# A change to a kernel

A Trainium2 kernel in raw Bass. Each change is traced through the code before it is run; then its result is given, and at the end why.

## The inputs

From the reference program:

~~~python
D_MODEL = 2048
BATCH = 1
SEQ = 128
DEPTH = 1
DEC_BATCH = 1
DEC_SEQ = 512
PAST_LEN = 128
GRID_W = 64
MIX_WIDTH = D_MODEL
GLA_WIDTH = MIX_WIDTH // 2
POOL_WIDTH = MIX_WIDTH - GLA_WIDTH
GLA_HEADS = 4
GLA_DV = GLA_WIDTH // GLA_HEADS
GLA_DK = GLA_DV // 2
GLA_KEY_WIDTH = GLA_HEADS * GLA_DK
GLA_GATE_RANK = 16
GLA_GATE_TEMP = 16.0
GLA_CHUNK = 64
POOL_WINDOWS = (2, 4, 8, 16)
POOL_GROUPS = len(POOL_WINDOWS)
POOL_GROUP_DIM = POOL_WIDTH // POOL_GROUPS
D_FF = ((8 * D_MODEL + 2) // 3 + 255) // 256 * 256
ALPHA = (2 * DEPTH) ** 0.25
BETA = (8 * DEPTH) ** -0.25
LN_EPS = 1e-5
Q_OFF = 0
K_OFF = Q_OFF + GLA_KEY_WIDTH
V_OFF = K_OFF + GLA_KEY_WIDTH
G_OFF = V_OFF + GLA_WIDTH
AF_OFF = G_OFF + GLA_WIDTH
AB_OFF = AF_OFF + GLA_GATE_RANK
P_OFF = AB_OFF + GLA_GATE_RANK
IN_WIDTH = P_OFF + POOL_WIDTH
kernel_name = 'hymba_gla_pool_dit_step'
_drawn_inputs = setup_inputs
def setup_inputs(seed: int = 0) -> dict:
    key = jax.random.key(seed)
    ks = jax.random.split(key, 22)
    nrm = lambda k, shape, s: jax.random.normal(k, shape, jnp.float32) * s
    return {
        'x_prompt': nrm(ks[0], (BATCH, SEQ, D_MODEL), 1.0),
        'x_sample': nrm(ks[1], (DEC_BATCH, DEC_SEQ, D_MODEL), 1.0),
        'state_gla': nrm(ks[2], (DEPTH, 2, DEC_BATCH, GLA_HEADS, GLA_DK, GLA_DV), 0.5),
        'c': nrm(ks[3], (DEC_BATCH, D_MODEL), 1.0),
        'c_ctx': nrm(ks[4], (D_MODEL,), 1.0),
        'ln_in_g': 1.0 + nrm(ks[5], (D_MODEL,), 0.05),
        'ln_in_b': nrm(ks[6], (D_MODEL,), 0.02),
        'w_ada': nrm(ks[7], (DEPTH, D_MODEL, 6 * D_MODEL), 0.5 * D_MODEL ** -0.5),
        'b_ada': nrm(ks[8], (DEPTH, 6 * D_MODEL), 0.02),
        'w_in': nrm(ks[9], (DEPTH, D_MODEL, IN_WIDTH), D_MODEL ** -0.5),
        'w_a2': nrm(ks[10], (DEPTH, 2, GLA_GATE_RANK, GLA_KEY_WIDTH), GLA_GATE_RANK ** -0.5),
        'b_a': nrm(ks[11], (DEPTH, 2, GLA_KEY_WIDTH), 0.5),
        'gla_norm_g': 1.0 + nrm(ks[12], (DEPTH, GLA_WIDTH), 0.05),
        'w_pool': nrm(ks[13], (DEPTH, POOL_GROUPS, POOL_GROUP_DIM, POOL_GROUP_DIM), POOL_GROUP_DIM ** -0.5),
        'pool_scale': 1.0 + nrm(ks[14], (DEPTH, POOL_WIDTH), 0.1),
        'w_out': nrm(ks[15], (DEPTH, MIX_WIDTH, D_MODEL), BETA * MIX_WIDTH ** -0.5),
        'ln1_g': 1.0 + nrm(ks[16], (DEPTH, D_MODEL), 0.05),
        'ln1_b': nrm(ks[17], (DEPTH, D_MODEL), 0.02),
        'w_gu': nrm(ks[18], (DEPTH, D_MODEL, 2 * D_FF), D_MODEL ** -0.5),
        'w_down': nrm(ks[19], (DEPTH, D_FF, D_MODEL), BETA * D_FF ** -0.5),
        'ln2_g': 1.0 + nrm(ks[20], (DEPTH, D_MODEL), 0.05),
        'ln2_b': nrm(ks[21], (DEPTH, D_MODEL), 0.02),
    }
def setup_inputs(seed=0):
    import zlib
    import numpy as np
    out = dict(_drawn_inputs(seed))
    spreads = {}
    factors = {'state_gla': 8.0,
     'gla_norm_g': 21.546,
     'pool_scale': 5.799,
     'ln1_b': 2.814,
     'ln2_b': 2.772}
    for name, (base, spread) in spreads.items():
        noise = np.random.default_rng([zlib.crc32(name.encode()), seed]).standard_normal(out[name].shape)
        drawn = base * np.exp(spread * noise) if base else spread * noise
        out[name] = __import__('jax').numpy.asarray(drawn.astype(out[name].dtype))
    for name, factor in factors.items():
        out[name] = (out[name] * factor).astype(out[name].dtype)
    return out
~~~

## The kernel

This version passes the check below. Parts that the changes do not touch are left out, as marked.

~~~python
import numpy as np
import concourse.bass as bass
from concourse import mybir
F32 = mybir.dt.float32
F32R = mybir.dt.float32r
U32 = mybir.dt.uint32
ALU = mybir.AluOpType
ACT = mybir.ActivationFunctionType
P = 128
D = 2048
KT = D // P
N_PROMPT, N_SAMPLE = 128, 512
T = N_PROMPT + N_SAMPLE
TT = T // P
HALF = T // 2
GRID_W = 64
ROWS = N_SAMPLE // GRID_W
HEADS, DK, DV = 4, 128, 256
# ... lines 19 to 30 left out
UNIT = 2048
N_IN = 33
N_OUT = 16
SC, SH = 0, 1
# ... lines 35 to 51 left out
KG_ORDER = (2, 3, 0, 1)
C_IDENT, C_TRI, C_ONES, C_IND = 0, 128, 384, 512
C_EPS = 516
# ... lines 55 to 63 left out
C_SUM = C_DEC + NCH
# ... lines 65 to 68 left out
L_PA, L_PB, L_PC, L_POOLED, L_RC, L_WP, L_STAGE = 10496, 11280, 11920, 12560, 13840, 14480, 14992
PAD = 8
PROW = GRID_W + 2 * PAD
PPR = N_PROMPT + 2 * PAD
S_XT, S_X = 0, 10240
# ... lines 74 to 77 left out
DG = 4
N_DG = FB // DG
# ... lines 80 to 86 left out
VER = HK * HALF
# ... lines 88 to 92 left out
N_PLAIN, ITEMS = 8 * PLAIN, 6 * PLAIN
# ... lines 94 to 96 left out
W_OF = (A11, A12, A12, A11, A21, A22, S1)
PLAIN_Q = (A11, A21, A12, A22)
PLAIN_PAIR, PLAIN_HALF = (0, 1, 1, 0), (0, 0, 1, 1)
PLAIN_BANK = ((1, 2), (3, 4), (5, 6), (7, 0))
TURN_V, TURN_S = (0, 6), (7, 5)
# ... lines 102 to 109 left out
LOW = 16384
# ... lines 111 to 114 left out
HIGH = 2560
STEP = 2048
SECTIONS = ((1, SC), (0, SH))
# ... lines 118 to 125 stand in the diff
def make_schedule():
    steps = []
    for n, (kind, h, j, _) in enumerate(PLAN):
# ... lines 129 to 136 left out
        for at, item in ((1, ("wa", h, 0)), (2, ("state", h, 0)), (4, ("gate", h, 0)),
                         (5, ("vT", h, 0)), (6, ("cum", h, 0)), (8, ("score", h, 0)),
                         (9, ("vT", h, 1)), (10, ("outer", h, 0)), (12, ("mix", h, 0)),
                         (12, ("gate", h, 1)), (14, ("state", h, 1)), (14, ("final", h, 0)),
                         (15, ("cum", h, 1)), (17, ("score", h, 1)), (20, ("outer", h, 1)),
                         (23, ("mix", h, 1)), (24, ("final", h, 1)), (25, ("square", h, 0)),
# ... lines 143 to 149 left out
        at = ADA_FROM + i * (ADA_TO - ADA_FROM) // ADA_STEPS
# ... lines 151 to 166 left out
def add_pairs(flat, fills):
    used = [0, 0]
# ... lines 169 to 171 left out
    for kind, a, b in flat:
# ... lines 173 to 185 left out
    for kind, a, b, _ in SCHEDULE:
# ... lines 187 to 192 left out
STAGE_AT = {key: i for i, key in enumerate(STAGE)}
# ... lines 194 to 206 left out
def backbone(nc, x_all, state_gla, w_ada, w_in_b, wa2, w_pool_l, w_out, w_gu_b, w_down, consts,
             vecs, rcnt, rows, y_all, new_state):
    xn_d = nc.dram_tensor("normed_scratch", (TT, P, D), F32, kind="Internal").ap()
    hid_d = nc.dram_tensor("hidden_scratch", (FB, P, T), F32, kind="Internal").ap()
# ... lines 211 to 224 left out
    raw_w = nc.alloc_sbuf_tensor("raw_w", [P, 2, UNIT], F32)
    w_hi = nc.alloc_sbuf_tensor("w_hi", [P, 2, UNIT], F32R)
    w_lo = nc.alloc_sbuf_tensor("w_lo", [P, 2, UNIT], F32R)
    with nc.sbuf_tensor("low", [P, LOW], F32) as low:
        pass
    low_r = nc.alloc_sbuf_tensor("low_r", [P, LOW], F32R)
    high = nc.alloc_sbuf_tensor("high", [P, HIGH], F32)
    ps = nc.alloc_psum_tensor("ps", [P, 8, 512], F32)
    flat_ps = ps[:, :, :].rearrange("p b c -> p (b c)")
    def sem(name):
        return nc.alloc_semaphore(name)
    def cols(c, n):
        return perm[:, c:c + n]
    def lo(c, n):
        return low[:, c:c + n]
# ... lines 240 to 246 stand in the diff
    ones = cols(C_ONES, P)
    vec = lambda off, n: cols(C_VEC + off, n)
    cond_pad = cols(C_COND, 32 * KT).rearrange("p (k c) -> p k c", c=32)
    group_sum = cols(C_SUM, 2)
    mod_col = cols(C_MOD, 64).rearrange("p (s k c) -> p s k c", s=2, c=2)
    fold = cols(C_FOLD, 64).rearrange("p (s k c) -> p s k c", s=2, c=2)
    b_ada_col = vec(V_BADA, 64).rearrange("p (s k) -> p s k", s=4)
    def tri(d):
        return cols(C_TRI + d * P, P)
    def mv(t, i, n=1):
        return cols(C_MV + 4 * t + i, n)
    def first_slot(i):
# ... lines 259 to 271 stand in the diff
    u_raw, u_half = (x[:, W_U:W_U + 10240].rearrange("p (t k j c) -> p j k t c", t=TT, k=KT, j=2)
                     for x in (low, low_r))
    w_slots = [w[:, :, :].rearrange("p s c -> p (s c)") for w in (w_hi, w_lo)]
    raw_flat = raw_w[:, :, :].rearrange("p s c -> p (s c)")
    def version(v, part, k):
        if v == B11:
            at = X_FIRST + VER * part + HALF * k
            return low_r[:, at:at + HALF]
# ... lines 280 to 285 left out
    def whole(v, part):
# ... lines 287 to 290 left out
        if v == B12:
            return u_half[:, 0, HK * (1 - part):HK * (1 - part) + HK]
        return u_half[:, part, HK * (v - T4):HK * (v - T4) + HK]
    def raw_version(v, part=1):
        if v in X_SLOT:
            at = KT * T * part + VER * X_SLOT[v]
            return x_raw[:, at:at + VER]
        return u_raw[:, part, HK * (v - T4):HK * (v - T4) + HK]
    def by_token(ap):
# ... lines 300 to 306 stand in the diff
    def prod_bank(n):
        return ps[:, (n + 1) % 8, 0:HALF]
    def post_a(b):
        return high[:, F_A + HALF * (b % 2):F_A + HALF * (b % 2) + HALF]
    def hid_half(b, half):
        at = F_HF + T * (b % 2) + HALF * half
        return high[:, at:at + HALF]
    post_b, sil = high[:, F_B:F_B + HALF], high[:, F_SIL:F_SIL + HALF]
    consts_in = sem("consts_in")
    x_in = [sem(f"x_in{i}") for i in range(3)]
    raw_in = [sem("raw_in0"), sem("raw_in1")]
    cond_ready = sem("cond_ready")
# ... lines 319 to 328 stand in the diff
    mod_rows = sem("mod_rows")
    x_normed = sem("x_normed")
# ... lines 331 to 333 left out
    w_hi_done = sem("w_hi_done")
    split_done = sem("split_done")
    unit_used = sem("unit_used")
    zin_evac = sem("zin_evac")
# ... lines 338 to 406 left out
    down_hi = sem("down_hi")
# ... lines 408 to 428 left out
        at = TAIL * P if j >= LAST_B else 0
# ... lines 430 to 442 left out
    def _(sp):
        sp.dma_start(perm[:, 0:C_VEC], consts).then_inc(consts_in, 16)
        sp.dma_start(vec(0, N_VEC), vecs).then_inc(consts_in, 16)
        def load_x(t):
            if t >= 3:
# ... lines 448 to 459 stand in the diff
            if u >= 2:
                sp.wait_ge(split_done, u - 1)
            sp.dma_start(raw_w[:, u % 2, :], src).then_inc(raw_in[u % 2], 16)
        def load_ada(i):
# ... lines 464 to 484 stand in the diff
                load_unit(a + 3, w_out_v[0, KG_ORDER[a + 3 - N_IN]])
            elif kind == "ada":
# ... lines 487 to 489 left out
            elif kind == "row_store":
                x, k = USES["adasum", a, 0][0]
                sp.wait_ge(drained[x], k + 1)
                sp.dma_start(mod_d[ADA[a // 4][2], :, (a % 4) * 512:(a % 4) * 512 + 512],
                             high[0:2, H_ROW:H_ROW + 512]).then_inc(row_out, 16)
# ... lines 495 to 572 left out
        def load_quad(i, q):
            b = (0, 1, 0)[i] if i < 3 else i - 1
            unit, half = 2 * b + q // 2, q % 2
            if i == 0:
                sp.wait_ge(split_done, FU - 1 if q >= A21 else FU)
# ... lines 578 to 594 left out
        def load_hid(j):
# ... lines 596 to 602 left out
            src = hid_d[DG * (j % N_DG):DG * (j % N_DG) + DG].rearrange("k p c -> p k c")
            sp.dma_start(hid_raw(j), src[:, :, hid_cols(j)[0]]).then_inc(hid_in[j % 2], 16)
        def load_down(j):
            if j < 2:
                sp.wait_ge(prod_split, N_ITEM - 7 + (4 if j == 0 else 6))
            elif j - 2 <= LAST_B:
                sp.wait_ge(split_done, FU + j - 1)
# ... lines 610 to 612 left out
            sp.dma_start(raw_w[:, j % 2, :], w_down_v[nb, g]).then_inc(down_in[j % 2], 16)
        def store_hid(b):
            sp.wait_ge(gated, max(2 * PLAIN, 2 * b + 2))
            sp.dma_start(hid_d[b], high[:, F_HF + T * (b % 2):F_HF + T * (b % 2) + T]).then_inc(hid_out[b % 2], 16)
# ... lines 617 to 667 left out
    def _(pool):
        nc.gpsimd.memset(cols(C_COND, 32 * KT), 0.0).then_inc(cond_zero, 1)
# ... lines 670 to 673 left out
        for b in range(PLAIN, FB):
# ... lines 675 to 684 left out
            nc.gpsimd.tensor_tensor(quad(A11), quad(S1), quad(A11), ALU.subtract).then_inc(s2_formed, 1)
            pool.wait_ge(prod_split, split + 2)
# ... lines 687 to 693 stand in the diff
    @block.scalar
    def _(act):
        steps = [0]
        def link(ins):
            steps[0] += 1
            ins.then_inc(act_step, 1)
            act.wait_ge(act_step, steps[0])
# ... lines 701 to 738 stand in the diff
                    act.wait_ge(folded, k // 4 + 1)
                if k >= 2:
                    act.wait_ge(h_split, k - 1)
                nc.scalar.activation(tmp[:, 0:N_PROMPT], xT[:, k, 0:N_PROMPT], ACT.Identity,
                                     bias=fold[:, SH, k, 0:1], scale=fold[:, SC, k, 0:1])
                nc.scalar.activation(tmp[:, N_PROMPT:T], xT[:, k, N_PROMPT:T], ACT.Identity,
                                     bias=fold[:, SH, k, 1:2], scale=fold[:, SC, k, 1:2]).then_inc(h_tmp, 1)
# ... lines 746 to 760 left out
        def evac(n):
            kind, h, j, _ = PLAN[n]
            act.wait_ge(unit_used, n + 1)
            if n == 0:
                act.wait_ge(h_split, KT)
            if kind == "a":
# ... lines 767 to 769 left out
                ins.then_inc(zin_evac, 1)
            elif kind in "qk":
# ... lines 772 to 775 left out
                for half in range(2):
                    ins = nc.scalar.activation(half_of(dst, half), zin(n, half), ACT.Copy,
                                               scale=DK ** -0.5 if kind == "q" else 1.0)
                ins.then_inc(zin_evac, 1)
            elif kind == "v":
# ... lines 781 to 784 left out
                ins.then_inc(zin_evac, 1)
            elif kind == "g":
# ... lines 787 to 790 left out
                ins.then_inc(zin_evac, 1)
                act.wait_ge(zin_evac, n + 1)
                act.dma_start(gs_d[2 * h + j], stage_slot(i)).then_inc(spilled[i % 2], 16)
            else:
# ... lines 795 to 799 left out
                first = (HALF - N_PROMPT) // GRID_W
                nc.scalar.activation(lo(L_PA + PAD, N_PROMPT), zin(n, 0)[:, 0:N_PROMPT], ACT.Copy)
                nc.scalar.activation(grid[:, 0:first, PAD:PAD + GRID_W],
                                     zin(n, 0)[:, N_PROMPT:HALF].rearrange("p (r c) -> p r c", c=GRID_W),
                                     ACT.Copy)
                nc.scalar.activation(grid[:, first:ROWS, PAD:PAD + GRID_W],
                                     zin(n, 1).rearrange("p (r c) -> p r c", c=GRID_W),
                                     ACT.Copy).then_inc(zin_evac, 1)
        for kind, a, b, uses in SCHEDULE:
# ... lines 809 to 815 stand in the diff
                    for xx, kk in USES["mix", a - 1, 1]:
                        act.wait_ge(filled[xx], kk + 1)
                act.wait_ge(filled[x], k + 1)
                nc.scalar.activation(tiles(lo(L_V, TT * DV), DV)[:, :, b * P:(b + 1) * P],
                                     tiles(pair(x)), ACT.Copy).then_inc(drained[x], 1)
            elif kind == "gate":
# ... lines 822 to 827 left out
                nc.scalar.activation(e, e, ACT.Ln, bias=1.0).then_inc(softplus, 1)
            elif kind == "cum":
# ... lines 830 to 832 left out
                nc.scalar.activation(lo(L_E, T), pair(x), ACT.Exp).then_inc(expb, 1)
                nc.scalar.activation(lo(L_E3, T), lo(L_E3, T), ACT.Exp).then_inc(expd, 1)
                act.wait_ge(qe_done, g + 1)
                nc.scalar.activation(lo(L_E, T), pair(x), ACT.Exp,
                                     scale=-1.0).then_inc(drained[x], 1)
            elif kind == "score":
                x, k = uses[1]
                act.wait_ge(filled[x], k + 1)
                nc.scalar.activation(lo(L_LA, T), pair(x), ACT.Copy).then_inc(drained[x], 1)
# ... lines 842 to 845 left out
            elif kind == "norm":
                x, k = uses[0]
                act.wait_ge(filled[x], k + 1)
                nc.scalar.activation(lo(L_LA, T), pair(x), ACT.Ln, scale=1.0 / DV,
                                     bias=cols(C_EPS, 1)).then_inc(drained[x], 1)
                act.wait_ge(drained[x], k + 1)
                nc.scalar.activation(lo(L_LA, T), lo(L_LA, T), ACT.Exp, scale=-0.5).then_inc(rms_done, 1)
            elif kind == "poolmm":
                for blk, (x, k) in enumerate(uses):
# ... lines 855 to 857 left out
                    nc.scalar.activation(stage_slot(i), pair(x), ACT.Copy,
                                         scale=vec(V_PSC + 2 * a + blk, 1)).then_inc(drained[x], 1)
                    act.wait_ge(drained[x], k + 1)
                    act.dma_start(mix_d[8 + 2 * a + blk], stage_slot(i)).then_inc(spilled[i % 2], 16)
            elif kind == "adarow":
# ... lines 863 to 869 left out
                nc.scalar.activation(high[:, H_ROW:H_ROW + 512], ps[:, 3, :], ACT.Copy).then_inc(ada_row, 1)
            elif kind == "adasum":
                x, k = uses[0]
                act.wait_ge(filled[x], k + 1)
                nc.scalar.activation(high[0:2, H_ROW:H_ROW + 512], pair(x, 512)[0:2, :],
                                     ACT.Copy).then_inc(drained[x], 1)
        split_in(N_IN + 2)
        split_in(N_IN + 3)
        for t in range(TT):
            act.wait_ge(u_in[0 if t < 2 else 1], 32 if t < 2 else 48)
            nc.scalar.activation(u_acc[:, t, :], u_acc[:, t, :], ACT.Identity, bias=mv(TT + t, 3),
                                 scale=mv(TT + t, 2)).then_inc(x_normed, 1)
        for u in range(N_IN + 4, FU):
            split_in(u)
        def prod_round(w):
            b, i = PLAIN + (w - ITEMS) // 7, (w - ITEMS) % 7
            if w < 4:
                act.wait_ge(unit_used, FU - 1 if w < 2 else FU)
# ... lines 888 to 903 left out
            src = quad(PLAIN_Q[w % 4] if w < ITEMS else W_OF[i])
            nc.scalar.activation(weight(0, w), src, ACT.Copy).then_inc(prod_hi, 1)
        def round_version(out, src):
            nc.scalar.activation(out, src, ACT.Copy).then_inc(ver_hi, 1)
        def fold_s(a):
            kt, half = turned_of("s", a)
            act.wait_ge(turned_s, a + 1)
            src = ps[:, TURN_S[a % 2], 0:HALF]
            dst = (h11, h21, h22)[a // 4 if a < HK else 2]
            at = HALF * (kt % HK)
            if half == 0:
                nc.scalar.activation(dst[:, at:at + P], src[:, 0:P], ACT.Identity, bias=fold[:, SH, kt, 0:1],
                                     scale=fold[:, SC, kt, 0:1])
            skip = P if half == 0 else 0
            nc.scalar.activation(dst[:, at + skip:at + HALF], src[:, skip:HALF], ACT.Identity,
                                 bias=fold[:, SH, kt, 1:2], scale=fold[:, SC, kt, 1:2]).then_inc(folded_s, 1)
        def silu_plain(g):
# ... lines 921 to 924 left out
            nc.scalar.activation(out, ps[:, PLAIN_BANK[g][0], 0:HALF], ACT.Silu).then_inc(silu_done, 1)
        first, second = slice(0, VER // 2), slice(VER // 2, VER)
        prod_round(0)
        prod_round(1)
        for t in range(TT):
            act.wait_ge(ln1_moments, t + 1)
            nc.scalar.activation(mv(t, 2), mv(t, 1), ACT.Sqrt, bias=cols(C_EPS, 1)).then_inc(ln1_rstd, 1)
            act.wait_ge(ln1_scale, t + 1)
            nc.scalar.activation(u_acc[:, t, :], u_acc[:, t, :], ACT.Identity, bias=mv(t, 3),
                                 scale=mv(t, 2)).then_inc(ln1_normed, 1)
# ... lines 935 to 940 left out
        act.wait_ge(unit_used, FU)
# ... lines 942 to 972 left out
        def hid_round(j):
# ... lines 974 to 978 left out
            nc.scalar.activation(hid_slot(x_hi, j), hid_raw(j), ACT.Copy).then_inc(hid_hi, 1)
        def down_round(j):
            act.wait_ge(down_in[j % 2], 16 * (j // 2 + 1))
            if j < 2:
# ... lines 983 to 989 stand in the diff
                act.wait_ge(prod_done, n)
                act.wait_ge(gated, 2 * b - 2)
                nc.scalar.activation(post_a(b), prod_bank(n - 1), ACT.Copy).then_inc(first_copy, 1)
# ... lines 993 to 1012 left out
        def tail_root(t):
            act.wait_ge(moments, TT + t + 1)
            nc.scalar.activation(mv(t, 2), mv(t, 1), ACT.Sqrt, bias=cols(C_EPS, 1)).then_inc(scaled, 1)
# ... lines 1016 to 1026 left out
    def _(dve):
        steps = [0]
        def link(ins):
            steps[0] += 1
# ... lines 1031 to 1039 stand in the diff
                ins = nc.vector.bn_stats(at[:, 6 * i:6 * i + 6], tile[:, 512 * i:512 * i + 512])
            return ins
        def evac_turned(t):
            for b in range(4):
                i = 4 * t + b
                dve.wait_ge(turned, i + 1)
                nc.vector.tensor_copy(xT[:, 4 * b:4 * b + 4, t * P:(t + 1) * P],
                                      tiles(ps[:, 4 + b % 2, :])).then_inc(turned_out, 1)
        def affine(t, tile, gain, shift, done, n):
            dve.wait_ge(normed, n)
            link(nc.vector.tensor_tensor(tile, tile, gain, ALU.mult))
            nc.vector.tensor_tensor(tile, tile, shift, ALU.add).then_inc(done, 1)
        def ln_in(t):
# ... lines 1053 to 1058 stand in the diff
        def fold_norm(v_off, k, n):
            gain = vec(v_off + k, n).unsqueeze(2).to_broadcast([P, n, 2])
            shift = vec(v_off + KT + k, n).unsqueeze(2).to_broadcast([P, n, 2])
            one_sc = mod_col[:, SC, k:k + n]
            link(nc.vector.tensor_scalar(one_sc, one_sc, 1.0, None, ALU.add))
            nc.vector.tensor_tensor(fold[:, SC, k:k + n], one_sc, gain, ALU.mult)
            link(nc.vector.tensor_tensor(fold[:, SH, k:k + n], one_sc, shift, ALU.mult))
# ... lines 1066 to 1068 left out
        link(nc.vector.tensor_tensor(group_sum, ident[:, 0:2], ident[:, 32:34], ALU.add))
        link(nc.vector.tensor_tensor(group_sum, group_sum, ident[:, 64:66], ALU.add))
        nc.vector.tensor_tensor(group_sum, group_sum, ident[:, 96:98], ALU.add).then_inc(sums_ready, 1)
        def split_tile(src, k, done):
            link(nc.vector.tensor_copy(x_hi[:, k, :], src))
# ... lines 1074 to 1094 stand in the diff
                dve.wait_ge(h_tmp, k + 1)
                split_tile(high[:, PRO_TMP + (k % 2) * T:PRO_TMP + (k % 2) * T + T], k, h_split)
        def pool_tile(grp, j):
# ... lines 1098 to 1107 left out
            src, n, s, dst = lo(pa, PPR), PPR, 1, pb
            while s < w:
                n -= s
                link(nc.vector.tensor_tensor(lo(dst, n), src[:, 0:n], src[:, s:s + n], ALU.add))
                src, dst, s = lo(dst, n), (pc if dst == pb else pb), 2 * s
# ... lines 1113 to 1118 left out
            src, n, s, dst = grid, PROW, 1, pb
            while s < w:
# ... lines 1121 to 1123 left out
                src, dst, s = nxt, (pc if dst == pb else pb), 2 * s
# ... lines 1125 to 1136 left out
            if off < ROWS:
                link(nc.vector.tensor_tensor(o2[:, off:ROWS, :], o2[:, off:ROWS, :],
                                             run[:, 0:ROWS - off, :], ALU.subtract))
            link(nc.vector.tensor_tensor(out[:, N_PROMPT:T], out[:, N_PROMPT:T], rc[:, N_PROMPT:T],
                                         ALU.mult))
            nc.vector.tensor_tensor(o2, o2, grid[:, :, PAD:PAD + GRID_W], ALU.subtract).then_inc(pooled, 1)
# ... lines 1143 to 1150 stand in the diff
                slot = ADA[grp][2]
                dve.wait_ge(filled[x], k + 1)
                q = a % 4
# ... lines 1154 to 1165 left out
            elif kind == "cum":
# ... lines 1167 to 1175 left out
                nc.vector.tensor_tensor(lo(L_QE, T), lo(L_Q, T), lo(L_E, T), ALU.mult).then_inc(qe_done, 1)
                dve.wait_ge(expd, g + 1)
                nc.vector.tensor_tensor(lo(L_E3, T), lo(L_K, T), lo(L_E3, T), ALU.mult).then_inc(kd_done, 1)
                dve.wait_ge(drained[x], k + 1)
                nc.vector.tensor_tensor(lo(L_KE, T), lo(L_K, T), lo(L_E, T), ALU.mult).then_inc(ke_done, 1)
# ... lines 1181 to 1227 left out
            elif kind == "norm":
                dve.wait_ge(rms_done, a + 1)
                for dv in range(2):
                    o = lo(L_O + dv * T, T)
                    nc.vector.scalar_tensor_tensor(o, o, vec(V_NORM + 2 * a + dv, 1), lo(L_LA, T),
                                                   ALU.mult, ALU.mult).then_inc(o_normed, 1)
                heads_normed += 1
            elif kind == "pool":
                n = [i for i, p in enumerate(PLAN) if p[:3] == ("p", a, b)][0]
                dve.wait_ge(zin_evac, n + 1)
                pool_tile(a, b)
        n_in = [0, 0]
        for i in range(KT):
            kt = KG_ORDER[i // 4] * 4 + i % 4
            if i == KT - 4:
                dve.wait_ge(unit_used, N_IN)
# ... lines 1244 to 1253 left out
        def prod_rest(n):
            dve.wait_ge(prod_hi, n + 1)
            src = quad(PLAIN_Q[n % 4] if n < ITEMS else W_OF[(n - ITEMS) % 7])
# ... lines 1257 to 1305 left out
        def fold_v(a):
            kt, half = turned_of("v", a)
            dve.wait_ge(turned_v, a + 1)
            src = ps[:, TURN_V[a % 2], 0:HALF]
# ... lines 1310 to 1329 left out
        first, second = slice(0, VER // 2), slice(VER // 2, VER)
# ... lines 1331 to 1373 left out
        def finish(b):
            dve.wait_ge(silu_done, 2 * b + 2)
            dve.wait_ge(posted, 4 * (b - PLAIN) + 4)
            nc.vector.tensor_tensor(hid_half(b, 1), post_b, post_a(b), ALU.mult).then_inc(gated, 1)
        def post(m):
# ... lines 1379 to 1400 left out
            elif i == 5:
# ... lines 1402 to 1406 left out
                nc.vector.tensor_tensor(hid_half(b, 0), hid_half(b, 0), sil, ALU.mult).then_inc(gated, 1)
# ... lines 1408 to 1431 left out
        def ready_rows(nb):
# ... lines 1433 to 1439 left out
            for t in range(TT):
                blk = u_acc[:, t, nb * 512:nb * 512 + 512]
                nc.vector.tensor_tensor(blk, blk, high[:, G_LN:G_LN + 512],
                                        ALU.mult).then_inc(ln1_gained, 1)
# ... lines 1444 to 1448 left out
        def evac_down(nb, t):
# ... lines 1450 to 1459 left out
            link(nc.vector.tensor_tensor(acc, acc, high[:, at:at + 512], ALU.mult))
            nc.vector.scalar_tensor_tensor(blk, blk, ALPHA, acc, ALU.mult, ALU.add).then_inc(down_evac, 1)
            dve.wait_ge(down_evac, i + 1)
            ins = stats(u_acc[:, t, :], stat2_of(t), [nb])
            if nb == 3:
# ... lines 1465 to 1471 stand in the diff
        def rstd_of(t):
            dve.wait_ge(scaled, t + 1)
            nc.vector.reciprocal(mv(t, 2), mv(t, 2)).then_inc(late_root, 1)
        def piece(t, i):
            return folded_tile(t)[:, 4 * i:4 * i + 4], [row[:, 4 * i:4 * i + 4] for row in ln2_row]
        def gain_piece(t, i):
            tile, row = piece(t, i)
            dve.wait_ge(moments, TT + t + 1)
            nc.vector.scalar_tensor_tensor(tile, tile, mv(t, 0), row[0], ALU.subtract,
                                           ALU.mult).then_inc(centred, 1)
        def bias_piece(t, i):
# ... lines 1483 to 1485 left out
            nc.vector.scalar_tensor_tensor(tile, tile, mv(t, 2), row[1], ALU.mult, ALU.add).then_inc(y_done, 1)
# ... lines 1487 to 1519 left out
    def _(pe):
        mm = nc.tensor.matmul
        pe.wait_ge(consts_in, 32)
        pe.wait_ge(cond_ready, 1)
        def turn_x(t):
            pe.wait_ge(normed, t + 1)
            for b in range(4):
                if t or b >= 2:
                    pe.wait_ge(turned_out, 4 * t + b - 1)
# ... lines 1529 to 1532 left out
                ins.then_inc(turned, 1)
        def ada_step(bank, tile, m, done):
            for j in range(4):
                ins = mm(ps[32 * j:32 * j + 32, bank, :], cond_pad[:, 4 * m + j, :], tile[:, j, :],
                         start=m == 0, stop=m == 3)
            ins.then_inc(done, 1)
        def main_part(n, b):
            part = KG_ORDER[b] if n == N_IN - 1 else b
# ... lines 1541 to 1556 stand in the diff
            if b == 3:
                ins.then_inc(unit_used, 1)
            elif n == N_IN - 1:
                ins.then_inc(last_part, 1)
# ... lines 1561 to 1615 stand in the diff
                if i == 0:
                    pe.wait_ge(zin_evac, 2)
# ... lines 1618 to 1620 left out
                ada_step(3, ring_slot(i), b, ada_used)
            elif kind == "vT":
                x, k = uses[0]
                n = [i for i, p in enumerate(PLAN) if p[:3] == ("v", a, b)][0]
                pe.wait_ge(zin_evac, n + 1)
                take(x, k)
                src = L_STAGE + (STAGE_AT["v", a, b] % 2) * T
# ... lines 1628 to 1630 left out
            elif kind == "gate":
                x, k = uses[0]
                pe.wait_ge(zin_evac, 1)
# ... lines 1634 to 1717 left out
            elif kind == "adacol":
# ... lines 1719 to 1721 left out
                for kk in range(4):
                    ins = mm(pair(x, 8)[:, 2 * kk:2 * kk + 2], high[:, H_ROW + kk * P:H_ROW + (kk + 1) * P],
                             group_sum, start=True, stop=True)
                ins.then_inc(filled[x], 1)
        pe.wait_ge(zin_evac, N_IN)
        for x in range(2):
            pe.wait_ge(drained[x], FILLS[x])
# ... lines 1729 to 1735 stand in the diff
                    if kg == 0 and i >= 7:
                        pe.wait_ge(out_evac, i - 6)
                    for k in range(4):
# ... lines 1739 to 1741 left out
                        rh = w_hi[:, s, k * 512:(k + 1) * 512]
# ... lines 1743 to 1751 left out
                    elif t == TT - 1:
                        ins.then_inc(unit_used, 1)
# ... lines 1754 to 1776 left out
        def product(out, w, v, n, first, last):
            for k in range(HK):
# ... lines 1779 to 1781 left out
                wh = weight(0, w)[:, k * P:(k + 1) * P]
                wl = weight(1, w)[:, k * P:(k + 1) * P]
# ... lines 1784 to 1826 left out
        for n in range(N_PLAIN, N_PROD):
            pe.wait_ge(prod_split, n - 3)
            bank_free(n)
# ... lines 1830 to 1836 stand in the diff
                pe.wait_ge(late_split, j - LAST_B)
            pe.wait_ge(hid_split, j + 1)
# ... lines 1839 to 1928 left out
~~~

## The check

Each version is built for the chip and then run in the instruction-level simulator with its race detector on. The run must end, and the outputs must be finite and agree with the reference within bounds. A version can fail by a data race, a semaphore race, a deadlock, NaN or inf, wrong values, a read of memory that it has not written, or a refusal by the build. The simulator fills memory that was never written with NaN and refuses most reads of bytes that still belong to an earlier tile.

## Change 1, to the kernel above

~~~diff
--- before.py
+++ after.py
@@ -118,8 +118,12 @@
 FIRST_STEPS = 32
 RING = 3
 ADA = [(2, "row", 0), (4, "col", SC), (3, "col", SH), (5, "row", 1)]
-X_AFTER = {0: 1, 1: 2, 3: 3, 5: 4}
-TURN_AFTER = {0: 0, 1: 1, 3: 2, 4: 3, 6: 4}
+X_AFTER = {0: 2, 4: 3, 6: 4}
+UNIT_AFTER = {1: 0, 3: 1, 9: 2, 27: 3}
+TURN_AFTER = {1: 0, 3: 1, 5: 2, 6: 3, 8: 4}
+FIRST_SLOT = (0, 1, 2, 3, 0, 1, 2, 3, 4, 0, 1, 2, 4, 0, 1, 2, 4, 0, 1, 5, 4, 0, 1, 5, 4, 0, 5, 4, 0, 5, 4, 0)
+EARLY = 3
+W_THIRD = 12288
 N_ADA = 16
 ADA_STEPS = 4 * N_ADA
 ADA_FROM, ADA_TO = 8, 88
@@ -240,7 +244,13 @@
     def pair(x, n=T):
         return flat_ps[:, (4 + 2 * x) * 512:(4 + 2 * x) * 512 + n]
     def main_bank(n, half):
-        return 2 * n + half if n < 2 else (2 * (n - 2) + half) % 3
+        if n < 2:
+            return 2 * n + half
+        return 4 + half if n < EARLY else (2 * (n - EARLY) + half) % 3
+    def w_part(part, u):
+        if u == 2:
+            return low_r[:, W_THIRD + UNIT * part:W_THIRD + UNIT * part + UNIT]
+        return (w_hi, w_lo)[part][:, u if u < 2 else (u - 1) % 2, :]
     def tiles(ap, w=P):
         return ap.rearrange("p (t c) -> p t c", c=w)
     ident = cols(C_IDENT, P)
@@ -259,13 +269,12 @@
         if i < 4:
             at = KT * T - STEP * (i + 1)
             return first_ring[:, at:at + STEP].rearrange("p (k c) -> p k c", k=4)
-        return lo(S_X + (i - 4) * STEP, STEP).rearrange("p (k c) -> p k c", k=4)
-    def first_slot_of(i):
-        return i % 4 if i < 8 else (4, 5, 6, 0)[i % 4]
+        src = lo(S_X, STEP) if i == 4 else raw_w[:, 0, :]
+        return src.rearrange("p (k c) -> p k c", k=4)
     def ring_slot(i):
         src = high[:, H_RING:H_RING + STEP] if i % RING == 0 else lo(L_PA + (i % RING - 1) * STEP, STEP)
         return src.rearrange("p (k c) -> p k c", k=4)
-    FIRST_USES = [[i for i in range(FIRST_STEPS) if first_slot_of(i) == n] for n in range(7)]
+    FIRST_USES = [[i for i in range(FIRST_STEPS) if FIRST_SLOT[i] == n] for n in range(6)]
     xT = lo(S_XT, 10240).rearrange("p (k c) -> p k c", k=KT)
     u_acc = lo(W_U, 10240).rearrange("p (t c) -> p t c", t=TT)
     x_flat = [x[:, :, :].rearrange("p k c -> p (k c)") for x in (x_hi, x_lo)]
@@ -300,7 +309,7 @@
         return ap.rearrange("p (k t c) -> p k t c", k=HK, t=TT)
     h11, h12, h21, h22 = high[:, 0:VER], raw_version(T2, 0), raw_version(T3, 0), raw_version(B22)
     def weight(part, w):
-        s = (w + 2) % 4
+        s = w % 4
         return w_slots[part][:, QUAD * s:QUAD * s + QUAD]
     def quad(q):
         return lo(S_TMP, QUAD) if q == S1 else raw_flat[:, QUAD * q:QUAD * q + QUAD]
@@ -319,10 +328,12 @@
     mod_turned = sem("mod_turned")
     mod_cols = sem("mod_cols")
     moments = sem("moments")
+    in_root = sem("in_root")
+    in_scale = sem("in_scale")
     normed = sem("normed")
     turned = sem("turned")
     turned_out = sem("turned_out")
-    first_in = [sem(f"first_in{i}") for i in range(7)]
+    first_in = [sem(f"first_in{i}") for i in range(6)]
     first_used = sem("first_used")
     cond_zero = sem("cond_zero")
     sums_ready = sem("sums_ready")
@@ -448,12 +459,14 @@
                 sp.wait_ge(turned, 4 * (t - 2))
             sp.dma_start(lo(S_X + (t % 3) * D, D), x_t[t]).then_inc(x_in[t % 3], 16)
         def load_first(i):
-            n = first_slot_of(i)
+            n = FIRST_SLOT[i]
             before = [j for j in FIRST_USES[n] if j < i]
             if before:
                 sp.wait_ge(first_used, before[-1] + 1)
-            elif n >= 4:
-                sp.wait_ge(turned, (16, 20, 12)[n - 4])
+            elif n == 4:
+                sp.wait_ge(turned, 16)
+            elif n == 5:
+                sp.wait_ge(split_done, 3)
             group, part = SECTIONS[i // 4 % 2][0], i // 8
             sp.dma_start(first_slot(n), w_ada_v[group, part, i % 4]).then_inc(first_in[n], 16)
         def load_unit(u, src):
@@ -464,21 +477,26 @@
             a = i // 4
             if i >= RING:
                 sp.wait_ge(ada_used, i - RING + 1)
+            elif i:
+                sp.wait_ge(unit_used, EARLY)
             sp.dma_start(ring_slot(i), w_ada_v[ADA[a // 4][0], a % 4, i % 4]).then_inc(ada_in[i % RING], 16)
         load_x(0)
-        load_unit(0, w_in_b[0])
+        load_x(1)
         for i in range(FIRST_STEPS):
             load_first(i)
             if i in X_AFTER:
                 load_x(X_AFTER[i])
-            if i == 0:
-                load_unit(1, w_in_b[1])
-        load_unit(2, w_in_b[2])
+            if i in UNIT_AFTER:
+                load_unit(UNIT_AFTER[i], w_in_b[UNIT_AFTER[i]])
+        sp.wait_ge(first_used, FIRST_USES[5][-1] + 1)
+        load_unit(4, w_in_b[4])
         sp.wait_ge(h_split, KT)
         for i in range(RING):
             load_ada(i)
         for kind, a, b, uses in SCHEDULE:
             g = scan_index(a, b)
+            if kind == "main" and b == 2 and a < 2:
+                continue
             if kind == "main" and b == 2 and a + 3 < N_IN:
                 load_unit(a + 3, w_in_b[a + 3])
             elif kind == "main" and b == 2 and a + 3 < N_IN + 2:
@@ -687,7 +705,7 @@
             pool.wait_ge(s2_formed, n + 1)
             nc.gpsimd.tensor_tensor(quad(A12), quad(A12), quad(A11), ALU.subtract).then_inc(s4_formed, 1)
         for j in range(LAST_B + 1):
-            s = j % 2
+            s = (j + 1) % 2
             pool.wait_ge(down_hi, j + 1)
             nc.gpsimd.tensor_tensor(w_lo[:, s, :], raw_w[:, j % 2, :], w_hi[:, s, :].bitcast(F32),
                                     ALU.subtract).then_inc(split_done, 1)
@@ -701,38 +719,42 @@
         def split_in(u):
             s = u % 2
             act.wait_ge(raw_in[s], 16 * (u // 2 + 1))
-            if u >= 2:
-                act.wait_ge(unit_used, u - 1)
-            nc.scalar.activation(w_hi[:, s, :], raw_w[:, s, :], ACT.Copy).then_inc(w_hi_done, 1)
+            if u == 2:
+                act.wait_ge(turned, 4 * TT)
+            elif u >= 3:
+                act.wait_ge(unit_used, u - 2 if u < 5 else u - 1)
+            nc.scalar.activation(w_part(0, u), raw_w[:, s, :], ACT.Copy).then_inc(w_hi_done, 1)
         act.wait_ge(consts_in, 32)
         act.wait_ge(cond_zero, 1)
         nc.scalar.activation(cond_pad[:, :, 0:2], vec(V_COND, 32).rearrange("p (k c) -> p k c", c=2),
                              ACT.Silu).then_inc(cond_ready, 1)
-        def deviation(t):
-            link(nc.scalar.activation(mv(t, 2), mv(t, 1), ACT.Ln, bias=cols(C_EPS, 1)))
-            link(nc.scalar.activation(mv(t, 2), mv(t, 2), ACT.Exp, scale=-0.5))
-            link(nc.scalar.activation(mv(t, 3), mv(t, 0), ACT.Copy, scale=mv(t, 2)))
-            link(nc.scalar.activation(mv(t, 3), mv(t, 3), ACT.Copy, scale=-1.0))
-        def normalise(t, tile, moments_done, n):
-            act.wait_ge(moments_done, n)
-            deviation(t)
-            nc.scalar.activation(tile, tile, ACT.Identity, bias=mv(t, 3),
-                                 scale=mv(t, 2)).then_inc(normed, 1)
+        def in_rooted(t):
+            act.wait_ge(moments, t + 1)
+            nc.scalar.activation(mv(TT + t, 2), mv(TT + t, 1), ACT.Sqrt, bias=cols(C_EPS, 1)).then_inc(in_root, 1)
+        def in_normalise(t):
+            act.wait_ge(in_scale, t + 1)
+            tile = lo(S_X + (t % 3) * D, D)
+            nc.scalar.activation(tile, tile, ACT.Identity, bias=mv(TT + t, 3),
+                                 scale=mv(TT + t, 2)).then_inc(normed, 1)
         def first_row(i):
             at = PRO_ROW + 512 * (i % 2)
             act.wait_ge(first_used, 4 * (i + 1))
             if i >= 2:
                 act.wait_ge(mod_turned, i - 1)
-            nc.scalar.activation(high[:, at:at + 512], ps[:, 6 + i % 2, :], ACT.Copy).then_inc(mod_rows, 1)
-        normalise(TT, lo(S_X, D), moments, 1)
-        split_in(0)
-        normalise(TT + 1, lo(S_X + D, D), moments, 2)
-        split_in(1)
-        for t in range(2, TT):
-            normalise(TT + t, lo(S_X + (t % 3) * D, D), moments, t + 1)
+            nc.scalar.activation(high[:, at:at + 512], ps[:, 6, :], ACT.Copy).then_inc(mod_rows, 1)
+        for t in range(TT):
+            in_rooted(t)
+            in_normalise(t)
+            if t == 1:
+                first_row(0)
+            if t in (1, 3):
+                split_in(t // 2)
+        first_row(1)
+        split_in(2)
         for q in range(4):
-            first_row(2 * q)
-            first_row(2 * q + 1)
+            if q:
+                first_row(2 * q)
+                first_row(2 * q + 1)
             for k in range(4 * q, 4 * q + 4):
                 tmp = high[:, PRO_TMP + (k % 2) * T:PRO_TMP + (k % 2) * T + T]
                 if k % 4 == 0:
@@ -809,7 +831,8 @@
             g = scan_index(a, b) if kind in ("gate", "cum", "score", "outer", "mix") else 0
             if kind == "evac":
                 evac(a)
-                split_in(a + 2)
+                if a != 2:
+                    split_in(a + 3 if a < 2 else a + 2)
             elif kind == "vT":
                 x, k = uses[0]
                 if a and b == 0:
@@ -983,7 +1006,7 @@
                 act.wait_ge(prod_done, N_PROD - 2 + 2 * j)
             else:
                 act.wait_ge(down_used, j - 1)
-            nc.scalar.activation(w_hi[:, j % 2, :], raw_w[:, j % 2, :], ACT.Copy).then_inc(down_hi, 1)
+            nc.scalar.activation(w_hi[:, (j + 1) % 2, :], raw_w[:, j % 2, :], ACT.Copy).then_inc(down_hi, 1)
         for n in range(9, N_PROD):
             b, i = prod_of(n)
             if n > N_PLAIN and i == 1:
@@ -1031,9 +1054,8 @@
             ins.then_inc(dve_step, 1)
             dve.wait_ge(dve_step, steps[0])
         def split_rest(u):
-            s = u % 2
             dve.wait_ge(w_hi_done, u + 1)
-            nc.vector.tensor_tensor(w_lo[:, s, :], raw_w[:, s, :], w_hi[:, s, :].bitcast(F32),
+            nc.vector.tensor_tensor(w_part(1, u), raw_w[:, u % 2, :], w_part(0, u).bitcast(F32),
                                     ALU.subtract).then_inc(split_done, 1)
         def stats(tile, at, blocks):
             for i in blocks:
@@ -1053,6 +1075,10 @@
             dve.wait_ge(x_in[t % 3], 16 * (t // 3 + 1))
             link(stats(lo(S_X + (t % 3) * D, D), cols(C_STAT + 24 * (t % 2), 24), range(4)))
             nc.vector.bn_aggr(mv(TT + t, 0, 2), cols(C_STAT + 24 * (t % 2), 24)).then_inc(moments, 1)
+            dve.wait_ge(in_root, t + 1)
+            link(nc.vector.reciprocal(mv(TT + t, 2), mv(TT + t, 2)))
+            nc.vector.scalar_tensor_tensor(mv(TT + t, 3), mv(TT + t, 0), -1.0, mv(TT + t, 2), ALU.mult,
+                                           ALU.mult).then_inc(in_scale, 1)
         def add_bias(i, q, dst, src, done):
             bias = b_ada_col[:, i, 4 * q:4 * q + 4].unsqueeze(2).to_broadcast([P, 4, 2])
             nc.vector.tensor_tensor(dst, src, bias, ALU.add).then_inc(done, 1)
@@ -1074,21 +1100,20 @@
             nc.vector.tensor_tensor(x_lo[:, k, :], src, x_hi[:, k, :].bitcast(F32),
                                     ALU.subtract).then_inc(done, 1)
         ln_in(0)
-        split_rest(0)
-        ln_in(1)
-        evac_turned(0)
-        split_rest(1)
-        for t in range(2, TT):
+        for t in range(1, TT):
             ln_in(t)
             evac_turned(t - 1)
+            if t >= 3:
+                split_rest(t - 3)
         evac_turned(TT - 1)
+        split_rest(2)
         for q in range(4):
             for g in range(2):
                 i = 2 * q + g
                 section = SECTIONS[g][1]
                 dve.wait_ge(mod_turned, i + 1)
                 add_bias(section, q, mod_col[:, section, 4 * q:4 * q + 4, :],
-                         ps[:, 4 + g, 0:8].rearrange("p (k c) -> p k c", c=2), mod_cols)
+                         ps[:, 7, 8 * g:8 * g + 8].rearrange("p (k c) -> p k c", c=2), mod_cols)
             dve.wait_ge(mod_cols, 2 * q + 2)
             fold_norm(V_LNIN, 4 * q, 4)
             for k in range(4 * q, 4 * q + 4):
@@ -1143,8 +1168,8 @@
         heads_normed = 0
         for kind, a, b, uses in SCHEDULE:
             g = scan_index(a, b) if kind in ("gate", "cum", "score", "outer", "mix") else 0
-            if kind == "main" and b == 0 and a:
-                split_rest(a + 1)
+            if kind == "main" and b == 0 and a and a != 2:
+                split_rest(3 if a == 1 else a + 1)
             elif kind == "adacol":
                 x, k = uses[0]
                 grp = a // 4
@@ -1465,7 +1490,7 @@
                 link(ins)
                 nc.vector.bn_aggr(mv(t, 0, 2), stat2_of(t)).then_inc(moments, 1)
         def late_rest(j):
-            s = j % 2
+            s = (j + 1) % 2
             dve.wait_ge(down_hi, j + 1)
             nc.vector.tensor_tensor(w_lo[:, s, :], raw_w[:, j % 2, :], w_hi[:, s, :].bitcast(F32),
                                     ALU.subtract).then_inc(late_split, 1)
@@ -1541,16 +1566,16 @@
             for half in range(2):
                 for k in range(4 * part, 4 * part + 4):
                     first, last = b == 0 and k % 4 == 0, b == 3 and k % 4 == 3
-                    wh = w_hi[:, n % 2, k * P:(k + 1) * P]
-                    wl = w_lo[:, n % 2, k * P:(k + 1) * P]
+                    wh = w_part(0, n)[:, k * P:(k + 1) * P]
+                    wl = w_part(1, n)[:, k * P:(k + 1) * P]
                     out = ps[:, main_bank(n, half), 0:HALF]
                     xh = x_hi[:, k, half * HALF:(half + 1) * HALF]
                     xl = x_lo[:, k, half * HALF:(half + 1) * HALF]
-                    if n < 2 and half == 0:
+                    if n < EARLY and half == 0:
                         pe.wait_ge(h_split, k + 1)
-                    if n >= 2 and first:
-                        i = 2 * (n - 2) + half
-                        pe.wait_ge(zin_evac, 1 if i < 2 else 2 if i == 2 else 3 + (i - 3) // 2)
+                    if n >= EARLY and first:
+                        i = 2 * (n - EARLY) + half
+                        pe.wait_ge(zin_evac, 1 if i < 2 else 2 if i == 2 else 4 + (i - 3) // 2)
                     mm(out, wh, xh, start=first, stop=False)
                     mm(out, wh, xl, start=False, stop=False)
                     ins = mm(out, wl, xh, start=False, stop=last)
@@ -1561,55 +1586,49 @@
         def first_cols(i):
             pe.wait_ge(mod_rows, i + 1)
             pe.wait_ge(sums_ready, 1)
-            if i < 2:
-                pe.wait_ge(turned_out, 4 * TT)
-            else:
-                pe.wait_ge(mod_cols, i - 1)
+            if i:
+                pe.wait_ge(mod_cols, i)
             for k in range(4):
                 c = PRO_ROW + 512 * (i % 2) + k * P
-                ins = mm(ps[:, 4 + i % 2, 2 * k:2 * k + 2], high[:, c:c + P], group_sum,
+                at = 8 * (i % 2) + 2 * k
+                ins = mm(ps[:, 7, at:at + 2], high[:, c:c + P], group_sum,
                          start=True, stop=True)
             ins.then_inc(mod_turned, 1)
-        used = [0] * 7
+        used = [0] * 6
         for i in range(FIRST_STEPS):
-            n = first_slot_of(i)
+            n = FIRST_SLOT[i]
             used[n] += 1
-            q, g, m = i // 8, i // 4 % 2, i % 4
+            q, m = i // 8, i % 4
             pe.wait_ge(first_in[n], 16 * used[n])
-            if m == 0 and q:
-                pe.wait_ge(mod_rows, 2 * (q - 1) + g + 1)
-            ada_step(6 + g, first_slot(n), m, first_used)
+            if m == 0 and i:
+                pe.wait_ge(mod_rows, i // 4)
+            ada_step(6, first_slot(n), m, first_used)
             if i in TURN_AFTER:
                 turn_x(TURN_AFTER[i])
             if m == 0 and i:
-                if i == 4:
-                    pass
-                elif g == 0:
-                    if q == 1:
-                        first_cols(0)
-                    first_cols(2 * q - 1)
-                elif q:
-                    first_cols(2 * q)
-            if q and m == 2:
-                if g == 0:
-                    pe.wait_ge(split_done, 1)
-                else:
-                    pe.wait_ge(split_done, 2)
-                main_part(g, q - 1)
+                first_cols(i // 4 - 1)
+            if q and i % 8 in (3, 5, 7):
+                u = (i % 8 - 3) // 2
+                pe.wait_ge(split_done, u + 1)
+                if u == 2:
+                    pe.wait_ge(turned_out, 4 * TT)
+                main_part(u, q - 1)
         first_cols(7)
-        main_part(0, 3)
-        main_part(1, 3)
+        for u in range(EARLY):
+            main_part(u, 3)
         def pair_mm(x, n, c, w, rhs, start, stop, **kw):
             return mm(pair(x, 1024)[:, c:c + n], w, rhs, start=start, stop=stop, **kw)
         def take(x, k):
             if k:
                 pe.wait_ge(drained[x], k)
+            elif x == 0:
+                pe.wait_ge(zin_evac, EARLY)
         for kind, a, b, uses in SCHEDULE:
             g = scan_index(a, b) if kind in ("gate", "cum", "score", "outer", "mix") else 0
             if kind == "main":
                 if b == 0:
                     pe.wait_ge(split_done, a + 1)
-                if a >= 2:
+                if a >= EARLY:
                     main_part(a, b)
             elif kind == "ada":
                 i = 4 * a + b
@@ -1729,7 +1748,7 @@
         for nb in range(4):
             for kg in range(4):
                 u = N_IN + 4 * nb + kg
-                s = u % 2
+                s = (u - 1) % 2
                 pe.wait_ge(split_done, u + 1)
                 for t in range(TT):
                     i = TT * nb + t
@@ -1830,7 +1849,7 @@
             product(prod_bank(n), n - 4, prod_of(n)[1], n, True, True)
         for j in range(N_DOWN):
             nb, g, tokens = down_unit(j)
-            s = j % 2
+            s = (j + 1) % 2
             if j <= LAST_B:
                 pe.wait_ge(split_done, FU + j + 1)
             else:
~~~

### Trace

1. The diff, in order.
- Tables: `X_AFTER`, `UNIT_AFTER`, `TURN_AFTER`, `FIRST_SLOT` (32 entries, slots 0 to 5), `EARLY = 3`, `W_THIRD = 12288`.
- `main_bank`: unit 2 moves to banks 4 and 5, units from 3 on rotate over banks 0 to 2. `w_part`: unit 2's weights live in `low_r` 12288..16384, units from 3 on use slot `(u-1)%2`.
- `first_slot`: slot 4 is `lo(S_X)`, slot 5 is `raw_w[:,0]`. `weight`: `w%4`. New semaphores `in_root`, `in_scale`; `first_in` has 6.
- SP: new load waits and order, units 3 and 4 loaded before the schedule, ADA ring loads wait on `unit_used`.
- Pool, ACT, DVE and PE down units: weight slot `(j+1)%2`. Output units: `(u-1)%2`.
- ACT and DVE: the input norm uses Sqrt, reciprocal and a product; split order changes.
- PE: row sums all in bank 6, column results in bank 7, three early units, `take(0,0)` waits `zin_evac` 3.

2. Input norm. DVE posts `moments` t+1, ACT waits for it, takes Sqrt into column 2 and posts `in_root`. DVE waits, runs the reciprocal under `link`, then computes column 3 as mean times -1 times rstd and posts `in_scale`. ACT waits for that before Identity. Is column 0 visible to DVE? `in_root` t+1 implies `moments` t+1, so `bn_aggr` finished. The Trainium skill ("VectorE: DVE Perf Modes") says a same-engine read after write needs a wait; each one here has it. The product -mean·rstd is what `deviation` made, so the later `mv(TT + t, 3)` reader is fed.

3. Ring slots under `x_lo`. Slot n<4 covers 10240-2048(n+1) onward: slot 3 is 2048..4096, slot 2 is 4096..6144, slot 1 is 6144..8192, slot 0 is 8192..10240. Last uses are steps 7, 15, 22 and 31. DVE splits quarter q into 2560q..2560q+2560 after `mod_turned` 2q+2, posted after step 8, 16, 24, and after the loop. Quarter 0 meets slot 3 (7 < 8), quarter 1 slots 3 and 2 (15 < 16), quarter 2 slots 2 and 1 (22 < 24), quarter 3 slots 1 and 0 (all done). No reader is overtaken.

4. Slots 4 and 5. Slot 4 shares bytes with x tiles 0 and 3; `load_first(8)` waits `turned` 16, the end of tile 3. Slot 5 first loads at i=19 after `split_done` 3, so unit 2 in `raw_w[:,0]` has been read by ACT and then DVE. Uses are 19, 23, 26, 29; `load_unit(4)` waits `first_used` 30. `raw_in[0]` then stands at 48 for unit 4, matching `16*(4//2+1)`. Each repeated slot waits for its previous use, so `16*used[n]` cannot be met by two flights together.

5. Is there a cycle in the prologue?
- `first_row(0)` waits `first_used` 4. PE passes `turn_x(0)` after step 1, needing `normed` 1 and `turned_out` 1 and 2. DVE reaches `evac_turned(0)` after `ln_in(1)`, whose `in_root` 2 comes before `first_row(0)` on ACT. It moves.
- Step 4 waits `mod_rows` 1, satisfied. `load_x(3)` waits `turned` 4, `load_x(4)` waits 8 and follows load 6. `turn_x(3)` needs `turned_out` 13, hence `ln_in(4)`, whose load does not depend on `turned` 16.
- DVE at t=3 runs `split_rest(0)`: ACT split unit 0 at t=1, loaded after load 1. At t=4 `split_rest(1)` matches ACT's t=3.
- Step 8 waits `mod_rows` 2; then `turn_x(4)`; then `first_cols(1)` waits `mod_cols` 1, which lies behind DVE's `split_rest(2)`. That needs `split_in(2)`: `turned` 20, and unit 2 loaded after load 9. Load 9 waits only `first_used` 5, and `load_unit(2)` only `split_done` 1. No dependence on step 9 executing.
- Step 11 is `main_part(0,0)` with quarter 0 coming from `first_cols(1)`. Step 12 waits `mod_rows` 3, `first_row(2)` needs `first_used` 12. Step 16 waits `mod_rows` 4, with `first_used` 16 given. The last trip is alike.

6. PSUM. Bank 6: step 4q waits `mod_rows` for the previous group, so ACT's read has finished. Bank 7: `first_cols(i)` waits `mod_cols` i, so DVE has read the previous 8 columns; each product is complete in one matmul, so clearing bits loses no sum. Banks 4 and 5: unit 2 waits `turned_out` 20. "PSUM — Partial Sum Buffer" in the Trainium skill makes any two-engine overlap in one bank × quadrant an error; these waits cover whole banks. Main units: i=0,1 need evac 1; i=2 needs 2; i=3 (bank 0, last unit 3) needs 4; i=5 (bank 2, last unit 4) needs 5. The formula `4 + (i - 3)//2` gives 4 and 5.

7. The third weight slot. Its hi part covers x tiles 1 and 4, its lo part tile 2; `turned` 20 frees both, and DVE follows `w_hi_done` 3. Who overwrites it while PE reads? ADA ring 1 is 10496..12544 and ring 2 is 12544..14592: both wait `unit_used` 3. Ring 0 lies in `high`. L_STAGE begins at 14992, inside the lo part, and v and g evacuations write it. Head 0's v unit follows a, q and k if vT at +5 and +9 marks one unit each and cum needs q and k; then evac(3) waits `unit_used` 4. The PLAN lines are left out, so this rests on the visible offsets. SP's later loads sit behind `load_ada(1)`.

8. Steady splits. Unit 3 takes slot 0 after `unit_used` 1, unit 4 slot 1 after 2, unit 5 slot 0 after 4 (unit 3 done). ACT: evac 0→3, 1→4, 3→5, 32→34, then 35. DVE: main 1→3, 3→4, 32→33, leaving the next at 34 as before. SP skips a=0,1 and loads unit 5 at a=2. No unit is lost or doubled.

9. Later phases. Units 47 and 48 now sit in slots 0 and 1. `weight` for w=0,1 uses quads 0,1 (slot 0) after FU-1 = 48 uses, and w=2,3 slot 1 after FU. Down j=0 moves to slot 1 just as the quads rotated by two, so its `N_PROD - 2 + 2 * j` wait frees the same items as before. Raw indices stay `j%2`; Pool, DVE, ACT and PE all use `(j+1)%2`.

10. Can `take(0,0)` deadlock? It waits evac(2), which needs only `unit_used` 3, reached before the schedule. ACT would block only if it met a consumer of pair 0 before evac(2). Gate is at base+4, after unit 2 under step 7's order. An early adasum is near step 11 or 12, where the evac position is left out; nothing printed shows it earlier. Whether every first fill of pair 0 goes through `take` is also partly left out.

11. Weighing. No printed line yields a fault. The riskiest new access is unit 2's weights in `low_r`, closed by `act.wait_ge(turned, 4 * TT)` on writing and by `sp.wait_ge(unit_used, EARLY)` against the ring. The remaining doubt is the hidden order of adasum against evac(2). The forecast is a pass.

Verdict before the run: it passes the check (chance of passing: 83 in 100).

### Result

The version passed the check. It also gave the right result on a Trainium2 chip.

## Why change 1 passed

A near version failed with a data race:

~~~text
PsumBankConflict: PSUM bank conflict (core 0): DVE READ(ps) and the earlier PE WRITE(ps) both use PSUM bank 7, partitions 0-31, and nothing orders them: the earlier instruction is PE instruction #124 and engine DVE is only synchronized with PE instructions through #120.
Prior Instruction I-8042 :  PE Matmult out=[dt.float32@ps_set+3598:[[4096, 128], [1, 2]]] in=[dt.float32@perm_set+929:[[1443, 128], [1, 2]], dt.float32@high_set+896:[[2560, 128], [1, 128]]] start_tensor_calc=True stop_tensor_calc=True tile_size=(128, 128) tile_position=(0, 0)  update:S[mod_turned]++1
[cut]
~~~

From that version to this one:

~~~diff
--- before.py
+++ after.py
@@ -1587,6 +1587,6 @@
             pe.wait_ge(mod_rows, i + 1)
             pe.wait_ge(sums_ready, 1)
-            if i >= 2:
-                pe.wait_ge(mod_cols, i - 1)
+            if i:
+                pe.wait_ge(mod_cols, i)
             for k in range(4):
                 c = PRO_ROW + 512 * (i % 2) + k * P
~~~

The easiest place to break was PSUM bank 7. The even and the odd column results now share it: PE writes `ps[:, 7, at:at + 2]` with `at = 8 * (i % 2) + 2 * k`, and DVE reads `ps[:, 7, 8 * g:8 * g + 8]`. Alternating columns do not separate them, because the skill's PSUM page puts a collision at bank × quadrant, whatever the bytes.

`if i: pe.wait_ge(mod_cols, i)` makes PE wait until DVE has posted every earlier `add_bias`, so at most one result is outstanding. In the other direction, DVE waits for `mod_turned` i+1.

The near version waited only for `mod_cols` i-1, and not at all at i=1. That suited two results in separate banks; with one bank, PE could write result i while DVE still read result i-1. Its message fits: offset 3598 is 7·512+14, so `at` is 14, with i odd and k=3. PE #124 writes there, while DVE is synchronised only through #120. Which odd i, the message does not say; i=1, which had no wait, is likely. The version that waits for `mod_cols` i passed the check and was also right on the chip.

The trace in hindsight. Step 6 decided it: bank 7 is closed by `first_cols(i)` waiting for `mod_cols` i, the very line the near version lacked. The last step instead ranked unit 2's weights in `low_r` as the riskiest access; the near run points to bank 7. Step 7 rested on left-out PLAN lines for the order of the v unit, and step 10 on left-out lines for adasum and for which fills call `take`. The pass settles both for this schedule in the simulator, and the chip gave the right result.

To carry over. When results that alternated between PSUM banks are packed into columns of one bank on the same partitions, and the other engine reads each as soon as it is posted, recount the writer's wait: it must cover the other engine's read of the immediately preceding result, not the one before that.
